# A change to a kernel

A Trainium2 kernel in raw Bass. Each change is traced through the code before it is run; then its result is given, and at the end why.

## The inputs

From the reference program:

~~~python
D_MODEL = 1024
BATCH = 1
SEQ = 256
DEPTH = 2
CHUNK = 64
D_MIX = D_MODEL
HEAD_DIM = 64
LRU_WIDTH = D_MIX // 4
LRU_BLOCKS = 4
LRU_BLOCK_W = LRU_WIDTH // LRU_BLOCKS
LRU_CONV = 4
LRU_C = 8.0
SWA_HEADS = (D_MIX // 4) // HEAD_DIM
SWA_KV_HEADS = 2
SWA_GROUP = SWA_HEADS // SWA_KV_HEADS
SWA_WINDOW = 128
SWA_WIN_CHUNKS = SWA_WINDOW // CHUNK
DIFF_HEADS = (D_MIX // 2) // (2 * HEAD_DIM)
DIFF_VDIM = 2 * HEAD_DIM
Q_BLOCK = 128
REL_BUCKETS = 32
REL_MAX_DIST = 128
N_BIAS_HEADS = SWA_HEADS + DIFF_HEADS
D_FF = 2816
EPS = 1e-6
NEG_INF = -1e30
IN_SPLITS = (
    LRU_WIDTH,
    LRU_WIDTH,
    SWA_HEADS * HEAD_DIM,
    SWA_KV_HEADS * HEAD_DIM,
    SWA_KV_HEADS * HEAD_DIM,
    DIFF_HEADS * 2 * HEAD_DIM,
    DIFF_HEADS * 2 * HEAD_DIM,
    DIFF_HEADS * DIFF_VDIM,
)
D_IN = sum(IN_SPLITS)
IN_OFFSETS = tuple(int(v) for v in np.cumsum(IN_SPLITS)[:-1])
kernel_name = 'hybrid_parallel_heads_streaming_encoder'
~~~

The reference program's inputs, by name, type and shape:

~~~text
x: float32 [1, 256, 1024]
rel_bias: float32 [32, 8]
ffn1_norm_pre: float32 [2, 1024]
ffn1_norm_post: float32 [2, 1024]
ffn1_w_gate: float32 [2, 1024, 2816]
ffn1_w_up: float32 [2, 1024, 2816]
ffn1_w_down: float32 [2, 2816, 1024]
mix_norm_pre: float32 [2, 1024]
mix_norm_post: float32 [2, 1024]
w_in: float32 [2, 1024, 2560]
w_out: float32 [2, 1024, 1024]
lru_conv_w: float32 [2, 4, 256]
lru_conv_b: float32 [2, 256]
lru_w_a: float32 [2, 4, 64, 64]
lru_b_a: float32 [2, 256]
lru_w_x: float32 [2, 4, 64, 64]
lru_b_x: float32 [2, 256]
lru_lambda: float32 [2, 256]
swa_sinks: float32 [2, 4]
diff_lambda_q1: float32 [2, 64]
diff_lambda_k1: float32 [2, 64]
diff_lambda_q2: float32 [2, 64]
diff_lambda_k2: float32 [2, 64]
diff_head_gain: float32 [2, 4, 128]
ffn2_norm_pre: float32 [2, 1024]
ffn2_norm_post: float32 [2, 1024]
ffn2_w_gate: float32 [2, 1024, 2816]
ffn2_w_up: float32 [2, 1024, 2816]
ffn2_w_down: float32 [2, 2816, 1024]
~~~

## The kernel

This version passes the check below. Parts that the changes do not touch are left out, as marked.

~~~python
import math
from contextlib import ExitStack
import numpy as np
import concourse.bass as bass
from concourse import mybir
F32 = mybir.dt.float32
F32R = mybir.dt.float32r
I32 = mybir.dt.int32
ALU = mybir.AluOpType
ACT = mybir.ActivationFunctionType
AX = mybir.AxisListType.X
P = 128
L, S, D, FF = 2, 256, 1024, 2816
NT = S // P
KT = D // P
PAIRS = FF // (2 * P)
UC = 2 * P
HD = 64
# ... lines 19 to 22 left out
RING = 5
# ... lines 24 to 37 left out
U_LRU_X, U_DQ0, U_DK0, U_DQ1, U_DK1, U_SWQ, U_SWKV, U_LRU_G = range(2, 10)
OUT_KT = (4, 6, 0, 2)
OUT_A, OUT_B, OUT_LRU, OUT_SWA = range(4)
OUT_UNITS = len(OUT_KT)
MIX_UNITS = IN_UNITS + OUT_UNITS
LAYER_UNITS = 2 * FFN_UNITS + MIX_UNITS
ALL_UNITS = L * LAYER_UNITS
STAGES = 3 * L
JOBS = 3
JOB_A, JOB_B, JOB_SWA = 0, 1, 2
JOB_KT = (4, 6, 2)
SHIFTS = 384
PC_CONV = 0
# ... lines 51 to 55 left out
def stage_unit(s, n):
    l, part = divmod(s, 3)
    return l * LAYER_UNITS + (0, FFN_UNITS, FFN_UNITS + MIX_UNITS)[part] + n
def ffn_unit(s, kind, pair):
    return stage_unit(s, FFN_ORDER.index((kind, pair)))
def last_unit(s):
    return stage_unit(s, (MIX_UNITS if s % 3 == 1 else FFN_UNITS) - 1)
# ... lines 63 to 72 left out
def quarter(s, t, h):
    return 4 * s + 2 * t + h
# ... lines 75 to 78 left out
class Chain:
    def __init__(self, eng, sem):
        self.eng, self.sem, self.n = eng, sem, 0
    def link(self, ins):
        self.n += 1
        ins.then_inc(self.sem, 1)
        self.eng.wait_ge(self.sem, self.n)
def program(nc, a, consts, out):
    ctx = ExitStack()
    with ctx:
        def sb(name, shape, dt=F32):
            return ctx.enter_context(nc.sbuf_tensor(name, shape, dt))
        def sem(name):
            return ctx.enter_context(nc.semaphore(name))
        ring_base = (nc.sbuf_base + 31) // 32 * 32
        raw = sb("raw", [P, RING, 2048])
        wlo = nc.alloc_sbuf_tensor_at("wlo", [P, RING, 2048], F32R, offset=ring_base)
        whi = sb("whi", [P, RING, 2048], F32R)
        xT = sb("xT", [P, KT, 2, S], F32R)
# ... lines 98 to 105 left out
        up_small = sb("up_small", [P, 2, S])
        gate = sb("gate", [P, 2, S])
        up = sb("up", [P, 2, S])
        tanh = sb("tanh", [P, 2, S])
        hid = sb("hid", [P, 2, S])
        lx = sb("lx", [P, 2, 3 + S])
        lg = sb("lg", [P, 2, S])
        swq = sb("swq", [P, 2, S])
        swk = sb("swk", [P, 2, S])
        swv = sb("swv", [P, NT, P])
        kdup = sb("kdup", [P, NT, 2 * P])
        dqk = sb("dqk", [P, 8, S])
# ... lines 118 to 138 left out
        UP = ctx.enter_context(nc.psum_tensor("UP", [P, 2048], F32))
        Y = ctx.enter_context(nc.psum_tensor("Y", [P, 2048], F32))
# ... lines 141 to 148 left out
        raw_loaded = [sem(f"raw_loaded{i}") for i in range(RING)]
        first_loaded, first_hi, first_lo = sem("first_loaded"), sem("first_hi"), sem("first_lo")
        hi_ready, lo_ready, unit_used = sem("hi_ready"), sem("lo_ready"), sem("unit_used")
        pre_loaded, post_loaded, params_loaded = sem("pre_loaded"), sem("post_loaded"), sem("params_loaded")
        y_banks, y_squared, y_weighed = sem("y_banks"), sem("y_squared"), sem("y_weighed")
# ... lines 154 to 175 left out
        def cols(k, w):
            return w[:, k % RING, :].rearrange("p (k n) -> p k n", k=KT)
        def rows(k, w):
            return w[:, k % RING, :].rearrange("p (k n) -> p k n", k=2)
        def bank(ps, b, lo=0, hi=512):
            return ps[:, 512 * b + lo:512 * b + hi]
        def feature_half(h):
            return slice(HALF * h, HALF * h + HALF)
# ... lines 184 to 186 left out
        def wait_y_bank(eng, s, b):
            if b < 2 * NT - 1:
                eng.wait_ge(y_banks, s * (2 * NT - 1) + b + 1)
            else:
                eng.wait_ge(unit_used, last_unit(s) + 1)
# ... lines 192 to 194 left out
        FIRST_GAIN = bank(UP, 2), bank(UP, 3)
# ... lines 196 to 198 left out
        lru_a, lru_gsq, lru_gtanh, lru_sqrt, lru_out = gate, up, tanh, hid, gate_small
# ... lines 200 to 203 left out
        SCORE_BANKS = (bank(Y, 0), bank(Y, 1), bank(Y, 2), bank(Y, 3))
        TURN_HI = (bank(UP, 2), bank(UP, 2), UP[:, 0:1024])
        TURN_LO = (bank(UP, 3), bank(UP, 3), bank(UP, 2))
        VALUES = (bank(UP, 2), bank(UP, 2), bank(UP, 0))
        OUT_TURNED = (bank(UP, 3), bank(UP, 3), bank(UP, 3))
        GATES = (bank(UP, 2), bank(UP, 3))
        KEYS = bank(Y, 0)
        @block.sync
        def _(sp):
            def row(t, l):
                return t[l:l + 1, :].rearrange("a n -> (a n)").partition_broadcast(P)
            def load(k, dst, src):
                if k >= RING:
                    sp.wait_ge(unit_used, k - RING + 1)
                sp.dma_start(dst, src).then_inc(raw_loaded[k % RING], 16)
            def load_cols(k, w, l, col):
                load(k, cols(k, raw), w[l].rearrange("(k p) n -> p k n", p=P)[:, :, col:col + UC])
            def load_rows(k, w, l, kt):
                load(k, rows(k, raw), w[l, kt * P:(kt + 2) * P, :].rearrange("(k p) n -> p k n", p=P))
            def load_pre(s):
                if s:
                    sp.wait_ge(xs_ready, quarter(s - 1, 1, 1) + 1)
                l, part = divmod(s, 3)
                sp.dma_start(gains[:, 0, :], row(a[("ffn1_norm_pre", "mix_norm_pre", "ffn2_norm_pre")[part]], l)).then_inc(pre_loaded, 16)
            def load_post(s):
                if s:
                    sp.wait_ge(y_weighed, 4 * s)
                l, part = divmod(s, 3)
                sp.dma_start(gains[:, 1, :], row(a[("ffn1_norm_post", "mix_norm_post", "ffn2_norm_post")[part]], l)).then_inc(post_loaded, 16)
            def ffn(s, first=0):
                l, part = divmod(s, 3)
                wg, wu, wd = (a[("ffn1_w_" if part == 0 else "ffn2_w_") + n] for n in ("gate", "up", "down"))
                for n, (kind, i) in enumerate(FFN_ORDER):
                    k = stage_unit(s, n)
                    if n >= first:
# ... lines 239 to 246 left out
            def mixer(s):
                l = s // 3
                for u, (kind, part) in enumerate(IN_ORDER):
                    load_cols(stage_unit(s, u), a["w_in"], l, COLUMN[kind] + UC * part)
# ... lines 251 to 254 left out
                for n, kt in enumerate(OUT_KT):
                    load_rows(stage_unit(s, IN_UNITS + n), a["w_out"], l, kt)
# ... lines 257 to 262 left out
            for h in range(2):
                sp.dma_start(cols(0, raw)[:, 4 * h:4 * h + 4, :],
# ... lines 265 to 272 left out
            for t in range(NT):
                for h in range(2):
                    sp.wait_ge(x_half, quarter(STAGES - 1, t, h) + 1)
# ... lines 276 to 278 left out
        def _(pool):
# ... lines 280 to 282 left out
            def small_parameters(l):
                if l:
                    pool.wait_ge(x_half, quarter(3 * l - 2, 1, 1) + 1)
# ... lines 286 to 306 left out
            pool.wait_ge(hi_ready, 8)
            small_parameters(0)
            pool.wait_ge(hi_ready, 12)
# ... lines 310 to 312 left out
            pool.dma_start(bias[:, :, :], bass.AP(scratch.tensor, P - 1, [[SHIFTS - 1, P], [P * SHIFTS, 8], [1, S]]))\
                .then_inc(shifted_loaded, 16)
            pool.wait_ge(shifted_loaded, 16)
            nc.gpsimd.memset(bias[0:HD, :, P + HD:S], NEG)
            nc.gpsimd.memset(bias[0:HD, 0:4, 0:HD], NEG)
            nc.gpsimd.memset(bias[HD:P, 0:4, 0:P], NEG).then_inc(bias_ready, 1)
            for l in range(1, L):
                pool.wait_ge(hi_ready, stage_unit(3 * l - 1, 14))
                small_parameters(l)
        @block.tensor
        def _(pe):
            def unit_ready(k):
                pe.wait_ge(hi_ready, k + 1)
                pe.wait_ge(lo_ready, k + 1)
# ... lines 327 to 343 stand in the diff
                    for stat, mov, start, stop in ((act_hi, h, first and n == 0, False), (act_hi, o, False, False),
                                                   (act_lo, h, False, last and n == len(parts) - 1)):
# ... lines 346 to 365 stand in the diff
                for kt in range(4 * h, 4 * h + 4):
                    tr = nc.tensor.transpose(UP[:, 1024 * t + P * kt:1024 * t + P * kt + P],
                                             xs[:, t, kt * P:(kt + 1) * P], ident[:, :])
                tr.then_inc(xs_turned, 1)
            def token_pair(s, t, first_signal):
                k = stage_unit(s, 0)
                assert k % RING + 1 < RING
                tok, dst = slice(t * P, t * P + P), bank(Y, 2 * t).rearrange("p (u n) -> p u n", u=2)
                def both(w, kt):
                    return w[:, k % RING:k % RING + 2, UC * kt:UC * kt + UC]
                if t == 0:
                    pe.wait_ge(hi_ready, k + 2)
                    pe.wait_ge(lo_ready, k + 2)
                for half in range(2):
                    part = range(4 * half, 4 * half + 4)
                    pe.wait_ge(xT_hi, quarter(s, t, half) + 1)
                    for kt in part:
                        nc.tensor.matmul(dst, xT[:, kt, 0, tok], both(whi, kt), start=kt == 0, stop=False)
                    for kt in part:
                        nc.tensor.matmul(dst, xT[:, kt, 0, tok], both(wlo, kt), start=False, stop=False)
                for kt in range(KT):
                    if kt % 4 == 0:
                        pe.wait_ge(xT_lo, quarter(s, t, kt // 4) + 1)
                    mm = nc.tensor.matmul(dst, xT[:, kt, 1, tok], both(whi, kt), start=False, stop=kt == KT - 1)
                mm.then_inc(unit_used if t else first_signal, 2)
            def first_unit(t):
                dst, tok = bank(Y, 2 * t, 0, UC), slice(t * P, t * P + P)
                h, o = cols(0, whi), cols(0, wlo)
                for half in range(2):
                    part = range(4 * half, 4 * half + 4)
                    pe.wait_ge(hi_ready if half else first_hi, 1)
                    pe.wait_ge(xT_hi, quarter(0, t, half) + 1)
                    for kt in part:
                        nc.tensor.matmul(dst, xT[:, kt, 0, tok], h[:, kt, :], start=kt == 0, stop=False)
                    pe.wait_ge(lo_ready if half else first_lo, 1)
                    for kt in part:
                        nc.tensor.matmul(dst, xT[:, kt, 0, tok], o[:, kt, :], start=False, stop=False)
                    pe.wait_ge(xT_lo, quarter(0, t, half) + 1)
                    for kt in part:
                        mm = nc.tensor.matmul(dst, xT[:, kt, 1, tok], h[:, kt, :], start=False, stop=kt == KT - 1)
                mm.then_inc(unit_used if t else tok_first, 1)
            def second_unit(t):
                dst, tok = bank(Y, 2 * t, UC, 2 * UC), slice(t * P, t * P + P)
                h, o = cols(1, whi), cols(1, wlo)
                pe.wait_ge(hi_ready, 2)
                for part in range(2):
                    for kt in range(KT):
                        nc.tensor.matmul(dst, xT[:, kt, part, tok], h[:, kt, :], start=kt == part == 0, stop=False)
                pe.wait_ge(lo_ready, 2)
                for kt in range(KT):
                    mm = nc.tensor.matmul(dst, xT[:, kt, 0, tok], o[:, kt, :], start=False, stop=kt == KT - 1)
                mm.then_inc(unit_used if t else tok_first, 1)
            def enter_first():
# ... lines 419 to 428 left out
                nc.tensor.matmul(UP[0:8, 0:SHIFTS], table[:, :], onehot[:, :], start=True, stop=True).then_inc(vec_done, 1)
# ... lines 430 to 440 left out
            def ffn(s):
                f = ffn_number(s)
                def hidden_parts(i):
                    return [(hidden(i)[:, n, 0, :], hidden(i)[:, n, 1, :]) for n in range(2)]
                def hidden_ready(i):
                    pe.wait_ge(hid_lo, hid_number(s, i) + 1)
                def gate_unit(i):
# ... lines 448 to 461 stand in the diff
                        for c in range(2):
                            tr = nc.tensor.transpose(bank(Y, 0, S * c + P * t, S * c + P * t + P),
                                                     hid[:, t, c * P:(c + 1) * P], ident[:, :])
                    tr.then_inc(tok_turned, 1)
                pe.wait_ge(xT_lo, quarter(s, 1, 1) + 1)
# ... lines 467 to 471 left out
                for i in range(2, PAIRS):
                    gate_unit(i)
                    up_unit(i)
                    if i < PAIRS - 1:
                        k = ffn_unit(s, "down", i - LAG)
                        unit_ready(k)
                        hidden_ready(i - LAG)
                        both_banks(k, hidden_parts(i - LAG), 0, i == LAG)
                        both_banks(k, hidden_parts(i - LAG), 1, i == LAG).then_inc(unit_used, 1)
                for i in TAIL:
                    k = ffn_unit(s, "down", i)
                    unit_ready(k)
                    hidden_ready(i)
                    if i < TAIL[-1]:
                        both_banks(k, hidden_parts(i), 0)
                    else:
                        for b in range(2):
                            token_rows(k, hidden_parts(i), 0, b, False, True).then_inc(y_banks, 1)
                for i in TAIL:
                    k = ffn_unit(s, "down", i)
                    if i < TAIL[-1]:
# ... lines 493 to 502 stand in the diff
                    pe.wait_ge(values_copied, NT * l + NT)
                elif j == JOB_B:
                    wait_tile_copied(pe, l, U_DK1, 1)
# ... lines 506 to 508 left out
                def operands(r, part):
# ... lines 510 to 513 left out
                for n in range(4):
                    r, part = n // 2, n % 2
                    q, k = operands(r, part)
                    half = slice(HD * part, HD * part + HD)
                    nc.tensor.matmul(SCORE_BANKS[part][:, S * r:S * r + S], q[half, P:S], k[half, :], start=True, stop=True)
                for n in range(4):
                    r, part = n // 2, n % 2
                    q, k = operands(r, part)
                    half = slice(HD * part, HD * part + HD)
                    mm = nc.tensor.matmul(SCORE_BANKS[2 + part][:, P * r:P * r + P], q[half, 0:P], k[half, 0:P],
                                          start=True, stop=True)
                mm.then_inc(scores_done, 1)
            def turn_keys(l):
                wait_tile_copied(pe, l, U_SWKV, 1)
                pe.wait_ge(logits_ready, 2 * (l * JOBS + JOB_B) + 2)
                for t in range(NT):
                    for h in range(2):
                        tr = nc.tensor.transpose(KEYS[:, S * h + P * t:S * h + P * t + P], kdup[:, t, P * h:P * h + P], ident[:, :])
# ... lines 532 to 542 left out
            def values(l, j):
                pe.wait_ge(turned_copied, l * JOBS + j + 1)
                n, w = (4, HD) if j == JOB_SWA else (2, P)
                probT, dst, lo_at = (logit if j == JOB_SWA else turned_diff), VALUES[j], 1024 if j == JOB_SWA else 512
                for m in range(n):
# ... lines 548 to 553 left out
                    nc.tensor.matmul(dst[:, col:col + w], probT[:, lo_at + P * m:lo_at + P * m + P], v[0],
                                     start=True, stop=True)
                    for s in range(2):
                        mm = nc.tensor.matmul(dst[:, 256 + col:256 + col + w],
                                              probT[:, P * (2 * m + s):P * (2 * m + s) + P], v[s],
                                              start=s == 0, stop=s == 1)
                mm.then_inc(att_done, 1)
# ... lines 561 to 567 left out
            def lru_gates(l):
                pe.wait_ge(conv_ready, l + 1)
                for g in range(2):
                    for t in range(2):
                        mm = nc.tensor.matmul(GATES[g][:, S * t:S * t + S], lruw[:, t, g, :], lru_conv[:, t, :],
                                              start=True, stop=True)
                mm.then_inc(gates_done, 1)
            def mixer(s):
                l = s // 3
                def in_tile(u, t):
                    k = stage_unit(s, u)
                    if t == 0:
                        unit_ready(k)
                    if u > U_LRU_X:
                        wait_tile_copied(pe, l, u - 1, t)
                    dst, h, o = bank(UP, t, 0, S), cols(k, whi), cols(k, wlo)
                    for kt in range(KT):
                        if u == U_SWKV:
                            tok = slice(t * P, t * P + P)
                            products = (xT[:, kt, 0, tok], h[:, kt, :]), (xT[:, kt, 0, tok], o[:, kt, :]), (xT[:, kt, 1, tok], h[:, kt, :])
                        else:
                            col = slice(t * P, t * P + P)
                            products = (h[:, kt, col], xT[:, kt, 0, :]), (h[:, kt, col], xT[:, kt, 1, :]), (o[:, kt, col], xT[:, kt, 0, :])
                        for n, (stat, mov) in enumerate(products):
                            mm = nc.tensor.matmul(dst, stat, mov, start=kt == n == 0, stop=kt == KT - 1 and n == 2)
                    mm.then_inc(unit_used if t else first_tile, 1)
                def out_unit(n):
                    return stage_unit(s, IN_UNITS + n)
                def mixed(n):
                    kt = OUT_KT[n]
                    return [(yT[:, kt + i, 0, :], yT[:, kt + i, 1, :]) for i in range(2)]
                def out_ready(n, order):
                    unit_ready(out_unit(n))
                    pe.wait_ge(mix_lo, l * OUT_UNITS + order)
                pe.wait_ge(xT_lo, quarter(s, 1, 1) + 1)
                in_tile(U_LRU_X, 0)
                in_tile(U_LRU_X, 1)
# ... lines 605 to 627 left out
                scores(l, JOB_SWA)
                in_tile(U_LRU_G, 1)
                values(l, JOB_B)
                pe.wait_ge(logits_ready, 2 * (l * JOBS + JOB_SWA) + 1)
# ... lines 632 to 657 stand in the diff
                    enter(s, first_tile if s % 3 == 1 else tok_first)
                if s % 3 == 1:
                    mixer(s)
                else:
                    ffn(s)
        @block.scalar
        def _(act):
            A = nc.scalar
            def split(k):
                if k >= ALL_UNITS:
                    return
                act.wait_ge(raw_loaded[k % RING], (k // RING + 1) * 16)
                if k >= RING:
                    act.wait_ge(unit_used, k - RING + 1)
                A.activation(whi[:, k % RING, :], raw[:, k % RING, :], ACT.Copy).then_inc(hi_ready, 1)
            def split_first(h):
                act.wait_ge(raw_loaded[0] if h else first_loaded, 16)
                part = slice(1024 * h, 1024 * h + 1024)
                A.activation(whi[:, 0, part], raw[:, 0, part], ACT.Copy).then_inc(hi_ready if h else first_hi, 1)
            def square_y(s, t, b):
                wait_y_bank(act, s - 1, 2 * t + b)
                A.activation(junk[:, feature_half(b)], bank(Y, 2 * t + b), ACT.Square,
                             accum_out=ss[:, t, POST, b:b + 1]).then_inc(y_squared, 1)
            def square_x(s, t, h):
                if s:
                    act.wait_ge(x_half, quarter(s - 1, t, h) + 1)
# ... lines 684 to 687 left out
            def norm_root(s, t, kind):
                factor = 1.0 if kind == PRE or (s - 1) % 3 == 1 else 0.5
                if kind == POST:
                    act.wait_ge(y_squared, quarter(s - 1, t, 1) + 1)
                else:
                    act.wait_ge(x_squared, quarter(s, t, 1) + 1)
# ... lines 694 to 696 left out
            def turned_hi(s, t, h):
                act.wait_ge(xs_turned, quarter(s, t, h) + 1)
                A.activation(xT[:, 4 * h:4 * h + 4, 0, t * P:t * P + P],
                             bank(UP, 2 * t + h).rearrange("p (k s) -> p k s", k=4), ACT.Copy).then_inc(xT_hi, 1)
            def load_root_table():
                act.wait_ge(eps_set, 1)
                A.activation(nw[:, 3, 3:4], epsb[:, :], ACT.Sqrt)
            def enter_first():
# ... lines 705 to 713 left out
                split(1)
# ... lines 715 to 730 left out
            def ffn(s):
                f = ffn_number(s)
                def hidden_hi(i):
                    act.wait_ge(hid_ready, pair_number(s, i) + 1)
                    if i >= 4:
                        act.wait_ge(unit_used, ffn_unit(s, "down", i - 4) + 1)
                    A.activation(hidden(i)[:, :, 0, :], hid[:, :, :], ACT.Copy).then_inc(hid_hi, 1)
                def token_tanh(t):
                    if t == 0:
                        act.wait_ge(tok_first, 2 * f + 2)
                    else:
                        act.wait_ge(unit_used, ffn_unit(s, "up", 0) + 1)
                    A.activation(tanh[:, t, :], bank(Y, 2 * t, 0, UC), ACT.Tanh, scale=0.5).then_inc(tok_tanh, 1)
                def first_hidden_hi():
                    act.wait_ge(tok_turned, f + 1)
                    A.activation(hidden(0)[:, :, 0, :], bank(Y, 0).rearrange("p (c s) -> p c s", c=2), ACT.Copy).then_inc(hid_hi, 1)
                def gate_parts(i, lead):
                    act.wait_ge(unit_used, ffn_unit(s, "gate", i) + 1)
                    A.activation(gate_small[:, :, :], UP[:, 0:1024].rearrange("p (f c) -> p f c", f=2)[:, :, S:2 * S],
# ... lines 750 to 755 left out
                def up_parts(i):
                    act.wait_ge(unit_used, ffn_unit(s, "up", i) + 1)
                    A.activation(up_small[:, :, :], UP[:, 1024:2048].rearrange("p (f c) -> p f c", f=2)[:, :, S:2 * S],
                                 ACT.Copy).then_inc(up_low, 1)
                split(stage_unit(s, 2))
                token_tanh(0)
                split(stage_unit(s, 3))
                token_tanh(1)
# ... lines 764 to 770 stand in the diff
                    up_parts(i)
                    split(ffn_unit(s, "up", i) + 4)
                    hidden_hi(i)
                    if LAG <= i < PAIRS - 1:
# ... lines 775 to 782 stand in the diff
                    if t == 0:
                        act.wait_ge(first_tile, l * IN_UNITS + 2)
                    else:
                        act.wait_ge(unit_used, stage_unit(s, 1) + 1)
                    A.activation(dv[:, t, :], bank(Y, 2 * t), ACT.Copy).then_inc(values_copied, 1)
                def tile(u, t):
                    if t:
                        act.wait_ge(unit_used, stage_unit(s, u) + 1)
                    else:
                        act.wait_ge(first_tile, l * IN_UNITS + u + 1)
                    src = bank(UP, t, 0, S)
                    if u == U_SWKV:
                        keys = src[:, 0:P].rearrange("p (h d) -> p h d", h=2).unsqueeze(2).to_broadcast([P, 2, 2, HD])
                        A.activation(kdup[:, t, :].rearrange("p (h c d) -> p h c d", h=2, c=2), keys, ACT.Copy)
                        ins = A.activation(swv[:, t, :], src[:, P:2 * P], ACT.Copy)
                    else:
                        dst = {U_LRU_X: lx[:, t, 3:3 + S], U_LRU_G: lg[:, t, :], U_SWQ: swq[:, t, :],
                               U_DQ0: dqk[:, t, :], U_DQ1: dqk[:, 2 + t, :],
                               U_DK0: dqk[:, 4 + t, :], U_DK1: dqk[:, 6 + t, :]}[u]
                        ins = A.activation(dst, src, ACT.Copy)
                    ins.then_inc(tile_copied, 1)
# ... lines 804 to 806 left out
                def exps(j, between):
# ... lines 808 to 811 left out
                    between()
# ... lines 813 to 833 left out
                def gate_tanhs():
                    act.wait_ge(gates_done, l + 1)
                    act.wait_ge(sp_ready, l + 1)
                    for g in range(2):
                        for t in range(2):
                            th = A.activation(lru_tanh[:, g, t, :], GATES[g][:, S * t:S * t + S], ACT.Tanh,
# ... lines 840 to 852 left out
                def sp(n):
                    split(stage_unit(s, n))
                sp(2)
                values_copy(0)
                sp(3)
# ... lines 858 to 865 stand in the diff
                tile(U_DK0, 0)
                gate_tanhs()
                sp(7)
                tile(U_DK0, 1)
# ... lines 870 to 897 left out
                output_hi(JOB_B)
                act.wait_ge(g_cubed, l + 1)
                A.activation(lru_gtanh[:, :, :], lru_gsq[:, :, :], ACT.Tanh, scale=GELU_C).then_inc(g_tanh, 1)
                copy_turned(JOB_SWA)
# ... lines 902 to 910 stand in the diff
                A.activation(sm[:, 0, 4:6], sm[:, 0, 0:2], ACT.Exp).then_inc(sp_exp, 1)
            load_root_table()
            enter_first()
            for s in range(STAGES):
# ... lines 915 to 925 left out
        def _(dve):
            chain = Chain(dve, dve_order)
            link = chain.link
            V = nc.vector
            def split(k):
                if k >= ALL_UNITS:
                    return
# ... lines 933 to 938 stand in the diff
                V.tensor_tensor(wlo[:, 0, part], raw[:, 0, part], whi[:, 0, part].bitcast(F32), ALU.subtract).then_inc(lo_ready if h else first_lo, 1)
            def rsqrt4(y, sums, scale, eps):
                v, half, w, t = (nw[:, i, 0:4] for i in range(4))
                def times_squared(factor):
# ... lines 943 to 953 left out
            def norm_base(s, t, kind):
                factor = 1.0 if kind == PRE or (s - 1) % 3 == 1 else 0.5
                scale, eps = 1.0 / (D * factor * factor), EPS / (factor * factor)
                if kind == POST:
                    dve.wait_ge(y_squared, quarter(s - 1, t, 0) + 1)
                else:
                    dve.wait_ge(x_squared, quarter(s, t, 0) + 1)
                V.tensor_scalar(base_sum[:, t, kind:kind + 1], ss[:, t, kind, 0:1], scale, eps, ALU.mult, ALU.add).then_inc(root_base, 1)
                link(V.tensor_scalar(half_sum[:, t, kind, 0:1], ss[:, t, kind, 0:1], -0.5 * scale, -0.5 * eps, ALU.mult, ALU.add))
            def norm_scale(s, t, kind):
                factor = 1.0 if kind == PRE or (s - 1) % 3 == 1 else 0.5
                y, w, half = rs[:, t, kind:kind + 1], rw[:, t, kind:kind + 1], half_sum[:, t, kind, 1:2]
                if kind == POST:
                    dve.wait_ge(y_squared, quarter(s - 1, t, 1) + 1)
                else:
                    dve.wait_ge(x_squared, quarter(s, t, 1) + 1)
                V.scalar_tensor_tensor(half, ss[:, t, kind, 1:2], -0.5 / (D * factor * factor), half_sum[:, t, kind, 0:1], ALU.mult, ALU.add)
                dve.wait_ge(root_ready, root_number(s, t, kind) + 1)
                link(V.reciprocal(y, root[:, t, kind:kind + 1]))
                link(V.scalar_tensor_tensor(w, y, half, y, ALU.mult, ALU.mult))
# ... lines 974 to 980 stand in the diff
                part = x[:, t, feature_half(h)]
                V.scalar_tensor_tensor(part, xs[:, t, feature_half(h)], rs[:, t, POST:POST + 1], part, ALU.mult, ALU.add).then_inc(x_half, 1)
            def weigh_x(s, t, h):
                if s:
                    dve.wait_ge(pre_loaded, 16 * s)
                    dve.wait_ge(x_half, quarter(s - 1, t, h) + 1)
# ... lines 987 to 992 left out
            def turned_lo(s, t, h):
                dve.wait_ge(xT_hi, quarter(s, t, h) + 1)
                tok = slice(t * P, t * P + P)
                V.tensor_tensor(xT[:, 4 * h:4 * h + 4, 1, tok], bank(UP, 2 * t + h).rearrange("p (k s) -> p k s", k=4),
# ... lines 997 to 1004 stand in the diff
                    add_y(s, t, h)
            def pre(s, t):
                norm_base(s, t, PRE)
# ... lines 1008 to 1010 left out
            def enter_first():
# ... lines 1012 to 1017 left out
                turned_lo(0, 1, 0)
                turned_lo(0, 1, 1)
                split(1)
# ... lines 1021 to 1028 stand in the diff
                turned_lo(s, 1, 0)
                turned_lo(s, 1, 1)
            def ffn(s):
                f = ffn_number(s)
                def token_hidden(t):
                    dve.wait_ge(tok_tanh, 2 * f + t + 1)
                    link(V.scalar_tensor_tensor(gate[:, t, :], tanh[:, t, :], 1.0, bank(Y, 2 * t, 0, UC), ALU.add, ALU.mult))
                    V.scalar_tensor_tensor(hid[:, t, :], gate[:, t, :], 0.5, bank(Y, 2 * t, UC, 2 * UC), ALU.mult, ALU.mult).then_inc(tok_hid, 1)
                def first_hidden_lo():
                    dve.wait_ge(hid_hi, hid_number(s, 0) + 1)
                    V.tensor_tensor(hidden(0)[:, :, 1, :], bank(Y, 0).rearrange("p (c s) -> p c s", c=2),
                                    hidden(0)[:, :, 0, :].bitcast(F32), ALU.subtract).then_inc(hid_lo, 1)
                def hidden_lo(i):
                    dve.wait_ge(hid_hi, hid_number(s, i) + 1)
                    V.tensor_tensor(hidden(i)[:, :, 1, :], hid[:, :, :], hidden(i)[:, :, 0, :].bitcast(F32), ALU.subtract).then_inc(hid_lo, 1)
                def gate_parts(i, lead):
# ... lines 1045 to 1049 left out
                    V.tensor_tensor(gate[:, :, :], UP[:, 0:1024].rearrange("p (f c) -> p f c", f=2)[:, :, 0:S],
# ... lines 1051 to 1054 left out
                def up_parts(i):
                    dve.wait_ge(up_low, pair_number(s, i) + 1)
                    V.tensor_tensor(up[:, :, :], UP[:, 1024:2048].rearrange("p (f c) -> p f c", f=2)[:, :, 0:S],
# ... lines 1058 to 1062 left out
                    V.scalar_tensor_tensor(hid[:, :, :], gate[:, :, :], 0.5, up[:, :, :], ALU.mult, ALU.mult).then_inc(hid_ready, 1)
                split(stage_unit(s, 2))
                token_hidden(0)
                split(stage_unit(s, 3))
                token_hidden(1)
                split(stage_unit(s, 4))
                split(stage_unit(s, 5))
                for i in range(1, PAIRS):
                    gate_parts(i, lambda: split(ffn_unit(s, "gate", i) + 4))
# ... lines 1072 to 1084 stand in the diff
                V.tensor_reduce(sm[:, 0, 0:2], lamv[:, 0:2 * HD].rearrange("p (i d) -> p i d", i=2), AX, ALU.add)
                V.tensor_scalar(sm[:, 14, 0:4], par[:, PC_BA:PC_BA + 4], 0.5, None, ALU.mult)
                in_maps = sink[:, :].rearrange("q (r p) -> q p r", p=2)
                for i, sign in enumerate((1.0, -1.0)):
# ... lines 1089 to 1102 left out
            def softplus(l):
# ... lines 1104 to 1111 left out
                link(V.tensor_tensor(sm[:, 1, 1:2], sm[:, 0, 5:6], sm[:, 0, 4:5], ALU.subtract))
                link(V.tensor_scalar(sm[:, 1, 0:1], sm[:, 1, 1:2], -lambda_start(l), None, ALU.add))
            small_parameters = lambda_dots, softplus_ratio, softplus
            def mixer(s):
                l = s // 3
                def sp(n):
                    split(stage_unit(s, n))
                def softmax_logits(j):
# ... lines 1120 to 1122 left out
                    for level, (maps, keys) in enumerate(((maps_hi, S), (maps_lo, P))):
                        for m in range(4):
                            part, r = divmod(m, 2)
                            head, n = {JOB_A: 4 + r, JOB_B: 6 + r, JOB_SWA: part + 2 * r}[j], 4 * level + m
                            ins = V.tensor_tensor_reduce(maps(logit)[:, m, :], SCORE_BANKS[2 * level + part][:, keys * r:keys * r + keys],
                                                         bias[:, head, S - keys:S], -SCALE, sinks[:, 1, n:n + 1] if j == JOB_SWA else 3.0e38,
                                                         ALU.add, ALU.min, sm[:, 2, n:n + 1])
                        if level and j == JOB_SWA:
                            link(ins)
                            ins = V.tensor_tensor(sm[:, 5, :], sm[:, 2, :], sinks[:, 0, :], ALU.add)
                        ins.then_inc(logits_ready, 1)
                def softmax_weights(j):
# ... lines 1135 to 1140 left out
                    first, second = (sm[:, i, :].rearrange("q (h p r) -> q h p r", h=2, p=2)[:, :, p, :] for i, p in ((3, 0), (4, 1)))
                    link(V.scalar_tensor_tensor(second, first, sm[:, 1, 0:1], second, ALU.mult, ALU.mult))
                    for maps, at in ((maps_hi, 0), (maps_lo, 4)):
                        for h in range(2):
                            ins = V.scalar_tensor_tensor(maps(prob)[:, 2 + h], maps(prob)[:, 2 + h], sm[:, 4, at + 2 + h:at + 3 + h],
                                                         maps(prob)[:, h], ALU.mult, ALU.add)
                    ins.then_inc(weights_ready, 1)
# ... lines 1148 to 1151 left out
                def job_output(j):
                    src = VALUES[j]
                    if j == JOB_SWA:
                        dve.wait_ge(att_done, l * JOBS + j + 1)
                        dve.wait_ge(weights_ready, l * JOBS + j + 1)
                        for t, r in ((0, sm[:, 4, 4:8]), (1, sm[:, 4, 0:4])):
                            ins = V.tensor_tensor(att[:, 2 * t:2 * t + 2, :].rearrange("p r (h d) -> p r h d", d=HD),
                                                  src[:, S * t:S * t + S].rearrange("p (r h d) -> p r h d", r=2, d=HD),
                                                  r.rearrange("p (h r) -> p r h", r=2).unsqueeze(3).to_broadcast([P, 2, 2, HD]),
                                                  ALU.mult)
                        ins.then_inc(att_ready, 1)
# ... lines 1163 to 1167 left out
                    for i in range(4):
                        head = i % 2 + (2 if j == JOB_B else 0)
                        ins = V.scalar_tensor_tensor(att[:, i, :], src[:, P * i:P * i + P], sm[:, 10, i:i + 1],
                                                     hgain[:, P * head:P * head + P], ALU.mult, ALU.mult)
                    ins.then_inc(att_ready, 1)
                def output_lo(n, kt, src):
                    dve.wait_ge(mix_hi, l * OUT_UNITS + n)
                    V.tensor_tensor(yT[:, kt:kt + 2, 1, :], src, yT[:, kt:kt + 2, 0, :].bitcast(F32), ALU.subtract).then_inc(mix_lo, 1)
                def job_lo(j, n):
                    output_lo(n, JOB_KT[j], OUT_TURNED[j].rearrange("p (f s) -> p f s", f=2))
                def conv():
                    wait_tile_copied(dve, l, U_LRU_X, 1)
                    for t in range(2):
                        ins = V.tensor_scalar(lru_conv[:, t, :], lx[:, t, 0:S], par[:, PC_CONV + 4 * t:PC_CONV + 4 * t + 1],
                                              par[:, PC_CB + t:PC_CB + t + 1], ALU.mult, ALU.add)
                    link(ins)
                    for tap in range(1, 4):
                        for t in range(2):
                            c = PC_CONV + 4 * t + tap
                            ins = V.scalar_tensor_tensor(lru_conv[:, t, :], lx[:, t, tap:tap + S], par[:, c:c + 1], lru_conv[:, t, :],
                                                         ALU.mult, ALU.add)
                        if tap < 3:
                            link(ins)
                    ins.then_inc(conv_ready, 1)
# ... lines 1192 to 1196 left out
                def recurrence():
                    dve.wait_ge(decay_sqrt, l + 1)
                    link(V.tensor_tensor(lru_conv[:, :, :], lru_conv[:, :, :], lru_sqrt[:, :, :], ALU.mult))
                    for t in range(2):
                        ins = V.tensor_tensor_scan(lru_out[:, t, :], lru_a[:, t, :], lru_conv[:, t, :], 0.0, ALU.mult, ALU.add)
                    link(ins)
# ... lines 1203 to 1229 left out
                sp(12)
                job_output(JOB_B)
                softmax_weights(JOB_SWA)
                gelu_cube()
# ... lines 1234 to 1244 stand in the diff
            V.memset(lruw[:, :, :, :], 0.0).then_inc(pad_zero, 1)
            enter_first()
            for s in range(STAGES):
                if s:
# ... lines 1249 to 1253 left out
            for t in range(NT):
                post(STAGES, t)
def shape_constants():
    rel = np.arange(SHIFTS) - (S - 1)
# ... lines 1258 to 1271 left out
def kernel(**inputs):
# ... lines 1273 to 1283 left out
    out = nc.dram_tensor("out_dram", (1, S, D), F32, kind="ExternalOutput").ap()
# ... lines 1285 to 1287 left out
~~~

## The check

Each version is built for the chip and then run in the instruction-level simulator with its race detector on. The run must end, and the outputs must be finite and agree with the reference within bounds. A version can fail by a data race, a semaphore race, a deadlock, NaN or inf, wrong values, a read of memory that it has not written, or a refusal by the build. The simulator fills memory that was never written with NaN and refuses most reads of bytes that still belong to an earlier tile.

## Change 1, to the kernel above

~~~diff
--- before.py
+++ after.py
@@ -327,17 +327,19 @@
             def keep_clock(n):
                 for _ in range(n):
                     nc.tensor.matmul(bank(Y, 1, 0, P), ident[:, :], ident[:, :], start=True, stop=True)
-            def feature_tile(dst, k, c):
+            def feature_unit(b, k):
                 h, o = cols(k, whi), cols(k, wlo)
                 pe.wait_ge(hi_ready, k + 1)
-                for kt in range(KT):
-                    nc.tensor.matmul(dst[:, 0:2 * S], h[:, kt, c:c + P], xT[:, kt, :, :].rearrange("p h s -> p (h s)"),
-                                     start=kt == 0, stop=False, skip_group_check=True)
+                for c in range(2):
+                    for kt in range(KT):
+                        nc.tensor.matmul(bank(UP, b + c), h[:, kt, c * P:c * P + P], xT[:, kt, :, :].rearrange("p h s -> p (h s)"),
+                                         start=kt == 0, stop=False, skip_group_check=True)
                 pe.wait_ge(lo_ready, k + 1)
-                for kt in range(KT):
-                    mm = nc.tensor.matmul(dst[:, S:2 * S], o[:, kt, c:c + P], xT[:, kt, 0, :],
-                                          start=False, stop=kt == KT - 1, skip_group_check=True)
-                return mm
+                for c in range(2):
+                    for kt in range(KT):
+                        mm = nc.tensor.matmul(bank(UP, b + c, S, 2 * S), o[:, kt, c * P:c * P + P], xT[:, kt, 0, :],
+                                              start=False, stop=kt == KT - 1, skip_group_check=True)
+                mm.then_inc(unit_used, 1)
             def token_rows(k, parts, t, b, first, last):
                 h, o = rows(k, whi), rows(k, wlo)
                 for n, (act_hi, act_lo) in enumerate(parts):
@@ -346,20 +348,15 @@
                         mm = nc.tensor.matmul(bank(Y, 2 * t + b), stat[:, t * P:(t + 1) * P],
                                               mov[:, n, 512 * b:512 * b + 512], start=start, stop=stop)
                 return mm
-            def half_rows(k, parts, n):
+            def both_banks(k, parts, t, first=False, steps=range(6)):
                 h, o = rows(k, whi), rows(k, wlo)
-                act_hi, act_lo = parts[n]
-                for stat, mov, stop in ((act_hi, h, False), (act_hi, o, False), (act_lo, h, n == 1)):
-                    mm = nc.tensor.matmul(bank(Y, 3), stat[:, P:2 * P], mov[:, n, 512:1024], start=False, stop=stop)
-                return mm
-            def both_banks(k, parts, t, first=False, of=(0, 1)):
-                h, o = rows(k, whi), rows(k, wlo)
-                for n in of:
+                for step in steps:
+                    n, product = divmod(step, 3)
                     act_hi, act_lo = parts[n]
-                    for stat, mov, start in ((act_hi, h, first and n == 0), (act_hi, o, False), (act_lo, h, False)):
-                        for b in range(2):
-                            mm = nc.tensor.matmul(bank(Y, 2 * t + b), stat[:, t * P:(t + 1) * P],
-                                                  mov[:, n, 512 * b:512 * b + 512], start=start, stop=False)
+                    stat, mov = ((act_hi, h), (act_hi, o), (act_lo, h))[product]
+                    for b in range(2):
+                        mm = nc.tensor.matmul(bank(Y, 2 * t + b), stat[:, t * P:(t + 1) * P],
+                                              mov[:, n, 512 * b:512 * b + 512], start=first and step == 0, stop=False)
                 return mm
             def turn(s, t, h):
                 pe.wait_ge(xs_ready, quarter(s, t, h) + 1)
@@ -448,14 +445,12 @@
                     k = ffn_unit(s, "gate", i)
                     if i > 1:
                         pe.wait_ge(gate_sum, pair_number(s, i - 1) + 1)
-                    feature_tile(bank(UP, 0), k, 0)
-                    feature_tile(bank(UP, 1), k, P).then_inc(unit_used, 1)
+                    feature_unit(0, k)
                 def up_unit(i):
                     k = ffn_unit(s, "up", i)
                     if i > 1:
                         pe.wait_ge(up_sum, pair_number(s, i - 1) + 1)
-                    feature_tile(bank(UP, 2), k, 0)
-                    feature_tile(bank(UP, 3), k, P).then_inc(unit_used, 1)
+                    feature_unit(2, k)
                 def turn_first_pair():
                     for t in range(NT):
                         pe.wait_ge(tok_hid, 2 * f + t + 1)
@@ -493,10 +488,9 @@
                         both_banks(k, hidden_parts(i), 1).then_inc(unit_used, 1)
                     else:
                         token_rows(k, hidden_parts(i), 1, 0, False, True).then_inc(y_banks, 1)
-                        half_rows(k, hidden_parts(i), 0)
                         if s + 1 < STAGES:
                             turn(s + 1, 0, 0)
-                        half_rows(k, hidden_parts(i), 1).then_inc(unit_used, 1)
+                        token_rows(k, hidden_parts(i), 1, 1, False, True).then_inc(unit_used, 1)
             def scores(l, j):
                 if j == JOB_A:
                     wait_tile_copied(pe, l, U_DK0, 1)
@@ -632,26 +626,26 @@
                 out_ready(OUT_A, 1)
                 both_banks(out_unit(OUT_A), mixed(OUT_A), 0, True)
                 pe.wait_ge(logits_ready, 2 * (l * JOBS + JOB_SWA) + 2)
-                both_banks(out_unit(OUT_A), mixed(OUT_A), 1, True).then_inc(unit_used, 1)
+                both_banks(out_unit(OUT_A), mixed(OUT_A), 1, True, range(5))
                 turn_output(l, JOB_B)
+                both_banks(out_unit(OUT_A), mixed(OUT_A), 1, False, range(5, 6)).then_inc(unit_used, 1)
                 wait_tile_copied(pe, l, U_LRU_G, 1)
                 turn_weights(l, JOB_SWA)
                 out_ready(OUT_B, 2)
                 both_banks(out_unit(OUT_B), mixed(OUT_B), 0)
                 values(l, JOB_SWA)
                 out_ready(OUT_LRU, 3)
-                both_banks(out_unit(OUT_LRU), mixed(OUT_LRU), 0, False, (0,))
+                both_banks(out_unit(OUT_LRU), mixed(OUT_LRU), 0, False, range(3))
                 turn_output(l, JOB_SWA)
-                both_banks(out_unit(OUT_LRU), mixed(OUT_LRU), 0, False, (1,))
+                both_banks(out_unit(OUT_LRU), mixed(OUT_LRU), 0, False, range(3, 6))
                 out_ready(OUT_SWA, 4)
                 for b in range(2):
                     token_rows(out_unit(OUT_SWA), mixed(OUT_SWA), 0, b, False, True).then_inc(y_banks, 1)
                 both_banks(out_unit(OUT_B), mixed(OUT_B), 1).then_inc(unit_used, 1)
                 both_banks(out_unit(OUT_LRU), mixed(OUT_LRU), 1).then_inc(unit_used, 1)
                 token_rows(out_unit(OUT_SWA), mixed(OUT_SWA), 1, 0, False, True).then_inc(y_banks, 1)
-                half_rows(out_unit(OUT_SWA), mixed(OUT_SWA), 0)
                 turn(s + 1, 0, 0)
-                half_rows(out_unit(OUT_SWA), mixed(OUT_SWA), 1).then_inc(unit_used, 1)
+                token_rows(out_unit(OUT_SWA), mixed(OUT_SWA), 1, 1, False, True).then_inc(unit_used, 1)
             enter_first()
             for s in range(STAGES):
                 if s:
@@ -764,7 +758,6 @@
                 split(stage_unit(s, 4))
                 split(stage_unit(s, 5))
                 for i in range(1, PAIRS):
-                    ahead = 4 if i < PAIRS - 1 else 3
                     gate_parts(i, lambda: split(ffn_unit(s, "gate", i) + 4))
                     if i == 1:
                         first_hidden_hi()
@@ -775,8 +768,8 @@
                         split(ffn_unit(s, "down", i - LAG) + 4)
                     if s % 3 == 0 and i == 3:
                         small_parameters(s // 3)
+                load_root_table()
                 split(last_unit(s) + 2)
-                load_root_table()
             def mixer(s):
                 l = s // 3
                 def values_copy(t):
@@ -858,8 +851,8 @@
                 values_copy(1)
                 sp(4)
                 tile(U_LRU_X, 0)
+                tile(U_LRU_X, 1)
                 sp(5)
-                tile(U_LRU_X, 1)
                 tile(U_DQ0, 0)
                 sp(6)
                 tile(U_DQ0, 1)
@@ -902,9 +895,9 @@
                 act.wait_ge(lru_ready, l + 1)
                 A.activation(yT[:, 0:2, 0, :], lru_out[:, :, :], ACT.Copy).then_inc(mix_hi, 1)
                 sp(14)
+                load_root_table()
                 output_hi(JOB_SWA)
                 sp(15)
-                load_root_table()
             def small_parameters(l):
                 act.wait_ge(sp_abs, l + 1)
                 A.activation(sm[:, 8, 0:2], sm[:, 7, 0:2], ACT.Exp, scale=-1.0)
@@ -933,6 +926,14 @@
                 dve.wait_ge(hi_ready, k + 1)
                 V.tensor_tensor(wlo[:, k % RING, :], raw[:, k % RING, :], whi[:, k % RING, :].bitcast(F32),
                                 ALU.subtract).then_inc(lo_ready, 1)
+            def split_half(k, h):
+                if k >= ALL_UNITS:
+                    return
+                dve.wait_ge(hi_ready, k + 1)
+                part = slice(1024 * h, 1024 * h + 1024)
+                ins = V.tensor_tensor(wlo[:, k % RING, part], raw[:, k % RING, part], whi[:, k % RING, part].bitcast(F32), ALU.subtract)
+                if h:
+                    ins.then_inc(lo_ready, 1)
             def split_first(h):
                 dve.wait_ge(hi_ready if h else first_hi, 1)
                 part = slice(1024 * h, 1024 * h + 1024)
@@ -974,7 +975,7 @@
                 link(V.scalar_tensor_tensor(y, w, 1.5, y, ALU.add, ALU.mult))
             def weigh_y(s, t, b):
                 dve.wait_ge(post_loaded, 16 * s)
-                dve.wait_ge(y_squared, quarter(s - 1, t, b) + 1)
+                wait_y_bank(dve, s - 1, 2 * t + b)
                 V.tensor_tensor(xs[:, t, feature_half(b)], bank(Y, 2 * t + b), gains[:, 1, feature_half(b)], ALU.mult).then_inc(y_weighed, 1)
             def add_y(s, t, h):
                 dve.wait_ge(y_weighed, quarter(s - 1, t, h) + 1)
@@ -997,8 +998,8 @@
                                 xT[:, 4 * h:4 * h + 4, 0, tok].bitcast(F32), ALU.subtract).then_inc(xT_lo, 1)
             def post(s, t, between=lambda: None):
                 weigh_y(s, t, 0)
+                between()
                 norm_base(s, t, POST)
-                between()
                 weigh_y(s, t, 1)
                 norm_scale(s, t, POST)
                 for h in range(2):
@@ -1021,8 +1022,9 @@
                 dve.wait_ge(vec_done, 1)
                 V.tensor_scalar(vec[:, :], UP[0:8, 0:SHIFTS], 1.0 / SCALE, None, ALU.mult).then_inc(vec_copied, 1)
             def enter(s):
-                post(s, 0)
+                post(s, 0, lambda: split_half(stage_unit(s, 1), 0))
                 pre(s, 0)
+                split_half(stage_unit(s, 1), 1)
                 post(s, 1, lambda: turned_lo(s, 0, 0))
                 turned_lo(s, 0, 1)
                 pre(s, 1)
@@ -1072,13 +1074,14 @@
                     if i == 1:
                         first_hidden_lo()
                     up_parts(i)
-                    split(ffn_unit(s, "up", i) + 4)
+                    if i < PAIRS - 1:
+                        split(ffn_unit(s, "up", i) + 4)
                     hidden_lo(i)
                     if LAG <= i < PAIRS - 1:
                         split(ffn_unit(s, "down", i - LAG) + 4)
                     if s % 3 == 0 and i in (3, 4, 5):
                         small_parameters[i - 3](s // 3)
-                split(last_unit(s) + 2)
+                split(last_unit(s) + 1)
             def lambda_dots(l):
                 dve.wait_ge(params_loaded, (l + 1) * 16 * N_PARAMS)
                 link(V.tensor_tensor(lamv[:, 0:2 * HD], lamv[:, 0:2 * HD], lamv[:, 2 * HD:4 * HD], ALU.mult))
@@ -1234,11 +1237,11 @@
                 job_lo(JOB_B, 2)
                 gelu_gate()
                 output_lo(3, 0, lru_out[:, :, :])
+                sp(13)
                 job_output(JOB_SWA)
-                sp(13)
+                split_half(stage_unit(s, 14), 0)
                 job_lo(JOB_SWA, 4)
-                sp(14)
-                sp(15)
+                split_half(stage_unit(s, 14), 1)
             V.memset(epsb[:, :], EPS).then_inc(eps_set, 1)
             V.memset(ones, 1.0).then_inc(ones_set, 1)
             V.memset(lx[:, :, 0:3], 0.0)
~~~

### Trace

1. The diff, in order:
 - PE: `feature_unit` replaces two `feature_tile` calls (UP banks b, b+1; hi then lo; one `unit_used`).
 - PE: `both_banks` takes `steps`; `half_rows` becomes `token_rows` on Y bank 3, after `turn(s+1,0,0)`.
 - PE mixer: the last product of OUT_A moves after `turn_output(l, JOB_B)`; OUT_LRU is cut at step 3.
 - ACT: unused `ahead` goes; `load_root_table` moves earlier; `tile(U_LRU_X,1)` moves before `sp(5)`.
 - DVE: new `split_half`; `weigh_y` waits on `wait_y_bank` instead of `y_squared`; `between()` moves before `norm_base`; `enter`, the ffn end and the mixer end move the lo-splits.

2. `feature_unit(0,k)`: does grouping the hi products of both columns damage accumulation? For c=0, kt=0 starts bank 0; for c=1, kt=0 starts bank 1. These are different zero regions. The lo products use `start=False` on columns 256:512 of the same banks, whose bits the hi products set. Operand slices `c*P:c*P+P` are 0:128 and 128:256, as before. `unit_used` rises once, on the last matmul; the Trainium skill states that matmuls complete in program order. The `gate_sum`/`up_sum` waits stay in front. Closed.

3. `both_banks`, steps 0..5: step 0 gives n=0 (hi,h), step 2 gives (lo,h), step 3 gives n=1, and step 5 is (act_lo,h) of n=1. `start=first and step==0` starts each of the two banks once. `range(5)` plus `range(5,6)` covers OUT_A; 0–2 plus 3–5 covers OUT_LRU. The interposed `turn_output` for JOB_B writes UP bank 3, not the open Y banks 2 and 3. No product is lost.

4. Bank 3 at a stage end: `token_rows(..., 1, 1, False, True)` issues the six products that the two `half_rows` calls gave. The intervening turn writes UP bank 0. `wait_y_bank` for b=3 uses `unit_used >= last_unit(s)+1`, attached to the final matmul. Bank 2 still has the third `y_banks`. These counts agree.

5. Can delaying OUT_A's `unit_used` hang? IN_UNITS is 10, from units 0..9, so OUT_A is unit 10. Loading or splitting unit 15 waits for unit 10. `turn_output(l, JOB_B)` depends on `job_output(JOB_B)`, placed after DVE `sp(12)`, which needs only units through 7 released. ACT's `sp(15)` is its last mixer action. No return edge appears in the printed lines.

6. Lo-split order. PE's loop shows `i == LAG` as the first down, starting at i=2; LAG is therefore 2, and the tail is 8, 9, 10. With up10 at n, last is n+3. gate10+4 is last; up10+4 would be last+1, now skipped and replaced by `split(last_unit(s)+1)`. Unit last+2 is `stage_unit(s+1,1)`, split in `enter(s+1)`. In the mixer, 14 is the next stage's unit 0 and dropped 15 is its unit 1. Each unit increments `lo_ready` once, in order. At the last stage, `k >= ALL_UNITS` returns; the final `post(STAGES,t)` uses the empty callback.

7. Is `split_half` legal and complete? Halves 0:1024 and 1024:2048 cover the slot. `wlo` is placed at the aligned ring base, apparently over `raw`, and the elementwise subtraction keeps the same positions. The second half carries the increment on strict-FIFO DVE. A slot's `raw` is reloaded only after `unit_used`, after PE has waited for `lo_ready`. Data use is sound.

8. Does late `lo_ready` lock PE? `token_pair(s,0)` waits for k+2. `split_half(...,1)` follows `pre(s,0)`; that needs Y banks 0 and 1, produced earlier. Its `hi_ready` comes from ACT's `split(last_unit(s)+2)` or `sp(15)`, both before ACT enters the next stage. In the mixer, `split_half(14,0)` needs ACT `sp(14)`, which precedes `output_hi(JOB_SWA)`. ACT's left-out `enter` order limits what can be said about `turned_lo(s,0,0)` before `norm_base(s,1,POST)`; no printed line makes a cycle.

9. ACT moves: `tile(U_LRU_X,1)` waits for unit 2, whose hi and lo parts are split earlier, so it does not need `sp(5)`. The early root-table activation writes `nw[:,3,3:4]`; its later Copy results are unaffected, since the Trainium skill puts copy in every table set.

10. `weigh_y`: is `y_squared` needed for values? DVE reads Y and writes `xs`; ACT reads Y and writes `junk` and `ss`. Bytes do not conflict, and `wait_y_bank` proves PE finished the bank. `norm_base` and `norm_scale` still wait for `y_squared` before using `ss`. Values and later Y overwrites stay protected: next-stage `xT` passes through the norm, hence through the squares.

11. Are ACT and DVE still kept out of the same bank? Stage 1, t=0, b=0: ACT `square_y` waits `y_banks >= 1` and reads all of `bank(Y, 0)`; DVE `weigh_y` now also waits `y_banks >= 1` and reads `bank(Y, 0)`. The old `dve.wait_ge(y_squared, quarter(0,0,0)+1)` placed DVE after the square's completion. That was the only ACT-to-DVE edge between the pair. `post_loaded` comes from a DMA; it gives no such edge. `norm_base`'s wait comes after the read. Nothing orders DVE before ACT either: the square does not wait on `y_weighed`.

12. Is read against read harmless? The Trainium skill's PSUM page says no: ScalarE-read with VectorE-read on one bank and quadrant raises `PSUM_COLLISION`, and such readers mostly get wrong data. Both reads cover 128 partitions and 512 columns, so all four quadrants meet. The same holds for banks 1, 2 and 3: bank 3 releases both through one `unit_used` value. Other printed pairs, such as `turned_lo` after `xT_hi` and `token_hidden` after `tok_tanh`, keep an edge between the engines.

13. Forecast weighing: accumulation, counts, slots and waits hold in the printed code. The fault is the unordered ACT and DVE reading of one Y bank, first in `enter(1)`. It is present at every stage boundary. It is a bank conflict rather than a byte conflict, so whether the detector objects to two reads leaves doubt. The expected failure is a data race of the PSUM-bank kind.

Verdict before the run: it fails with a data race (chance of passing: 36 in 100).

### Result

The version failed with a data race.

~~~text
PsumBankConflict: PSUM bank conflict (core 0): Activation READ(Y) and the earlier DVE READ(Y) both use PSUM bank 4, partitions 0-31, and nothing orders them: the earlier instruction is DVE instruction #142 and engine Activation is only synchronized with DVE instructions through #140.
Prior Instruction I-7886 : DVE TensorTensor wait:S[y_banks]>=1 out=[dt.float32@xs_set:[[2048, 128], [1, 512]]] in=[dt.float32@Y_set:[[2048, 128], [1, 512]], dt.float32@gains_set+1024:[[2048, 128], [1, 512]]] op=AluOpType.mult  update:S[y_weighed]++1
Current Instruction I-6505 : ACT Activation wait:S[y_banks]>=1 out=[dt.float32@junk_set:[[1024, 128], [1, 512]], dt.float32@ss_set:[[8, 128], [1, 1]]] in=[dt.float32@Y_set:[[2048, 128], [1, 512]], 0, 1, 0] func=ActivationFunctionType.Square  update:S[y_squared]++1
~~~

## Trying a fix

Step 11 found it. The message's Activation Square and DVE TensorTensor both wait only S[y_banks]>=1 and read Y's first bank, PSUM bank 4; Activation knows DVE through #140, not #142. The repair must order each pair; DVE's `y_squared` wait does so for all four banks.

~~~diff
--- before.py
+++ after.py
@@ -976,5 +976,5 @@
             def weigh_y(s, t, b):
                 dve.wait_ge(post_loaded, 16 * s)
-                wait_y_bank(dve, s - 1, 2 * t + b)
+                dve.wait_ge(y_squared, quarter(s - 1, t, b) + 1)
                 V.tensor_tensor(xs[:, t, feature_half(b)], bank(Y, 2 * t + b), gains[:, 1, feature_half(b)], ALU.mult).then_inc(y_weighed, 1)
             def add_y(s, t, h):
~~~

Each weighing read then starts after the square of its own bank, which itself follows the tensor engine's last write there, so both orders hold at every stage boundary. No count or space changes. The remaining risk is a second fault: `turned_lo(s, 0, 0)` now precedes `norm_base(s, 1, POST)`, and the scalar engine's `enter` is left out, so a cycle through `root_base` cannot be excluded. The squares likely come first, so passing is favoured. Chance of passing: 85 in 100.

The patched version passed the check.

The run confirms that the restored `y_squared` wait removes the conflict, and that `turned_lo(s, 0, 0)` before `norm_base(s, 1, POST)` closes no cycle, which the forecast left open because ACT's `enter` is left out; the patched version was not run on a chip. The patch cures the fault. It gives up the overlap of each weighing with the square of the same bank; the rest of the change stays.

## Why change 1 failed

The deciding rule is in the message and in the Trainium skill's PSUM page: ScalarE and VectorE reading one bank and quadrant at once raises `PSUM_COLLISION`, and the readers mostly get wrong data. Before the change, `square_y` raised `y_squared` on completion and DVE read only afterwards. A chip is exposed whenever the reads overlap, which the shared release allows (not run).

The trace in hindsight. Step 11 decided it, and step 12 gave the rule. The message settles the doubt in step 13: the detector does object to two reads. It reports PSUM bank 4, which is `bank(Y, 0)` if UP fills banks 0 to 3. Step 6 inferred LAG = 2 and tail pairs 8, 9, 10 from printed loops, since the definitions of `LAG` and `TAIL` are left out. Step 8 stayed open on ACT's unprinted `enter`, and step 5 on the left-out mixer lines. The patched version keeps the orders that both steps asked about and its run ended, so neither order closes a cycle in it.

To carry over. When a wait on another engine's completion is replaced by a wait on the producer, check whether the two consumers then read the same PSUM bank with nothing between them. On trn2 ScalarE and VectorE reads of one bank and quadrant must be ordered too.
